# A change to a kernel

A Trainium2 kernel in raw Bass. Each change is traced through the code before it is run; then its result is given, and at the end why.

## The inputs

From the reference program:

~~~python
D_MODEL = 1024
BATCH = 1
SEQ = 512
DEPTH = 1
PLE_DIM = 256
MLA_HEADS = 4
QK_NOPE_DIM = 128
QK_ROPE_DIM = 64
QK_HEAD_DIM = QK_NOPE_DIM + QK_ROPE_DIM
V_HEAD_DIM = 128
Q_LORA_RANK = 256
KV_LORA_RANK = 128
ROPE_THETA = 10000.0
MLA_WIDTH = MLA_HEADS * V_HEAD_DIM
Q_BLOCK = 128
MLSTM_HEADS = 4
MLSTM_HEAD_DIM = 128
MLSTM_WIDTH = MLSTM_HEADS * MLSTM_HEAD_DIM
CONV_WIDTH = 4
CHUNK = 64
D_MIX = MLA_WIDTH + MLSTM_WIDTH
IN_SIZES = (Q_LORA_RANK, KV_LORA_RANK, QK_ROPE_DIM, MLSTM_WIDTH, MLSTM_WIDTH, MLSTM_WIDTH, MLSTM_WIDTH, MLSTM_HEADS, MLSTM_HEADS)
D_IN = sum(IN_SIZES)
D_FF = ((8 * D_MODEL + 3 * 256 - 1) // (3 * 256)) * 256
EPS = 1e-6
DIFF_HEADS = 4
DIFF_HEAD_DIM = 64
DIFF_WIDTH = DIFF_HEADS * 2 * DIFF_HEAD_DIM
FOX_HEADS = 8
FOX_HEAD_DIM = 64
FOX_WIDTH = FOX_HEADS * FOX_HEAD_DIM
MIX_WIDTH = DIFF_WIDTH + FOX_WIDTH
IN_COLS = 3 * DIFF_WIDTH + 3 * FOX_WIDTH + FOX_HEADS
D_FF_2 = 4 * D_MODEL
N_BUCKETS = 32
MAX_DISTANCE = 128
NEG = -1e30
def setup_inputs(seed=0):
    out = dict(first_inputs(seed))
    for name, value in second_inputs(seed + 1).items():
        if name != "x":
            out[name + "_2"] = value
    return out
def setup_inputs(seed=0):
    import zlib
    import numpy as np
    out = dict(_drawn_inputs(seed))
    spreads = {}
    factors = {'q_norm': 4.841,
     'kv_norm': 2.756,
     'conv_b': 14.835,
     'gate_bias_i': 200.0,
     'b_f_2': 48.032,
     'lam_q1_2': 200.0,
     'lam_k1_2': 4.229,
     'lam_q2_2': 120.336,
     'lam_k2_2': 21.592,
     'subln_g_2': 2.743,
     'mlstm_norm': 5.226}
    for name, (base, spread) in spreads.items():
        noise = np.random.default_rng([zlib.crc32(name.encode()), seed]).standard_normal(out[name].shape)
        drawn = base * np.exp(spread * noise) if base else spread * noise
        out[name] = __import__('jax').numpy.asarray(drawn.astype(out[name].dtype))
    for name, factor in factors.items():
        out[name] = (out[name] * factor).astype(out[name].dtype)
    return out
~~~

## The kernel

This version passes the check below. Parts that the changes do not touch are left out, as marked.

~~~python
import math
from contextlib import ExitStack
import numpy as np
import concourse.bass as bass
from concourse import mybir
F32 = mybir.dt.float32
F32R = mybir.dt.float32r
I32 = mybir.dt.int32
ALU = mybir.AluOpType
ACT = mybir.ActivationFunctionType
AXIS_X = mybir.AxisListType.X
P = 128
S = 512
ST = S // P
# ... lines 15 to 18 left out
Q_RANK, KV_RANK, ROPE, NOPE, MLA_V, MLA_H = 256, 128, 64, 128, 128, 4
ML_H, ML_D, ML_W, TAPS = 4, 128, 512, 4
# ... lines 21 to 30 left out
DF_H, DF_D, FX_H, FX_D = 4, 64, 8, 64
# ... lines 32 to 35 left out
DF_SCALE = DF_D ** -0.5
FX_SCALE = FX_D ** -0.5
# ... lines 38 to 45 left out
CONV = [f"m{c}{h}" for h in range(ML_H) for c in "qk"]
# ... lines 47 to 79 left out
NORM_NO, SQ0, ADD0, RSTD0 = {}, {}, {}, {}
# ... lines 81 to 107 left out
ATTN = ["ml", "mla", "df", "fx"]
PASSES = {"first": ("ml", "mla"), "df": ("df",), "fx": ("fx",)}
HEADS = {"ml": ML_H, "mla": MLA_H, "df": DF_H, "fx": FX_H}
PER_UNIT = {"ml": (2, 1), "mla": (1, 1), "df": (2, 2), "fx": (1, 1)}
# ... lines 112 to 126 left out
EXPANDED = list(EXPANSIONS.values())
EXPANSION_SLAB = {key: ("exp0", "exp1", "exp2")[(key in ("kn0", "kn1", "kn2", "kn3", "qn0", "qn1")) + 2 * (key in ("qpe2", "qpe3", "qn2", "qn3"))]
                  for key in EXPANDED}
EXPANSION_BLOCK = {"qpe0": 0, "qpe1": 2, "v0": 4, "v1": 4, "v2": 4, "v3": 4, "kn0": 0, "kn1": 1, "kn2": 2, "kn3": 3, "qn0": 4, "qn1": 6,
# ... lines 131 to 136 stand in the diff
         "df": (halves("dk1", 0, 1) | halves("dq2", 2, 3) | halves("dk2", 4, 5) | halves("dq3", 6, 7) | halves("dk3", 8, 9)
                | halves("fq0", 10, 11) | halves("fk0", 12, 13) | halves("gates2", 14, 15) | halves("fq1", 16, 17) | halves("fk1", 18, 19)),
         "fx": (quarters("fq2", 0) | quarters("fk2", 4) | quarters("fq3", 8) | quarters("fk3", 12)
# ... lines 140 to 160 left out
LAG_EXP, LAG_NORM, LAG_T, LAG_LO, LAG_PV = 1, 2, 3, 4, 5
LAG_HEAD = LAG_PV + ST
# ... lines 163 to 166 left out
MIX_HI, MIX_LO, SET = 0, 8, 16
# ... lines 168 to 171 left out
ML_KEPT, ML_SQ = (4, 5, 6, 7), (12, 13, 14, 11)
# ... lines 173 to 177 left out
    first = SET + 6 * (h % 2)
# ... lines 179 to 191 left out
PROB, MO, TMP, SSUM, SQ, RSTD, NTILES = 0, 4, 8, 10, 11, 13, 14
# ... lines 193 to 202 left out
def at_head(a, step, lag):
    first = 0
    for other in PASSES[a] if a in PASSES else PASSES["first"]:
        if other == a:
            break
        first += HEADS[other]
    h = (step - lag) // ST - first
    return h if step >= lag and (step - lag) % ST == 0 and 0 <= h < HEADS[a] else None
def ml_products(i):
    first = S // 2 if i < ST // 2 else 0
# ... lines 213 to 215 left out
def plan_psum(sem):
    uses, freed = {}, {}
    def use(key, bank, full, free, turns=1, step=0):
        uses[key] = (bank, freed.get(bank), full)
# ... lines 220 to 222 left out
    def split(name):
# ... lines 224 to 228 left out
    def fill(key):
        own = SECOND_FILL_BANK if key in SECOND_FILLS else STAT_BANK
        if key[:2] == "oa":
            m = int(key[2])
            filled = (sem.slab_used, SLAB0["out2a"] + m // 2 + 1) if m % 2 else (sem.part_ready, m // 2 + 1)
            use(key, STAT_BANK, filled, (sem.part_kept, m + 1))
        elif key == "gates2":
            use(key, STAT_BANK, slab(key), (sem.forget_in, 1))
        elif key in EXPANDED:
            n = EXPANDED.index(key)
            filled = slab(EXPANSION_SLAB[key]) if key in LAST_EXPANSION else (sem.expanded, sum(k not in LAST_EXPANSION for k in EXPANDED[:n + 1]))
            use(key, own, filled, (sem.rope_read, 2 + int(key[3])) if key[:3] == "qpe" else split(key))
        elif key == "mlstat":
            use(("stat", "ml"), STAT_BANK, (sem.stat_ready, NORM_NO["ml"] + 1), (sem.ml_mean, 1))
        elif key[:6] == "mlnorm":
            h = int(key[6])
            filled = (sem.spread_ready, NORM_NO["ml"] + 1) if h == ML_H - 1 else (sem.ml_spread, h + 1)
            use(("spread", f"ml{h}"), own, filled, (sem.head_normed, h + 1))
        else:
            use(key, STAT_BANK, slab(key), (sem.projected, PROJECTED.index(key) + 1))
    def attention(g):
        for step in range(units_of(g) + LAG_TAIL):
            if fill_begun(g, step) and fill_begun(g, step) not in SECOND_FILLS:
                fill(fill_begun(g, step))
        for v in range(units_of(g)):
            a, u = unit_at(g, v)
            per, _ = PER_UNIT[a]
            for j in range(per):
                n = SCORE0[a] + per * u + j
                if a == "ml" and j == 1:
                    free = (sem.gated, u + 1)
                else:
                    free = (sem.exp_done, EXP0[a] + PER_UNIT[a][1] * u + j + 1)
                if a != "ml":
                    use(("score", a, u, j), SCORE_BANKS[a][(per * u + j) % len(SCORE_BANKS[a])], (sem.score_ready, n + 1), free)
                elif (u, 1) in ML_SCORES:
                    use(("score", a, u, j), ML_SCORES[u, j], (sem.score_ready, n + 1), free)
                elif j == 0:
                    use(("score", a, u, 0), ML_SCORES[u, 0], (sem.score_ready, n + 1), (sem.gated, u + 1))
                else:
                    uses["score", a, u, 1] = (ML_SCORES[u, 0], None, (sem.score_ready, n + 1))
            n = UNIT0[a] + u
            use(("pT", a, u), PT_BANKS[n % 2], (sem.pT_ready, n + 1), (sem.pT_lo, n + 1))
            if u % ST == ST - 1:
                n = HEAD0[a] + u // ST
                free = {"ml": (sem.sq_done, SQ0["ml"] + u // ST + 1), "df": (sem.ctx_read, u // ST + 1)}
                use(("ctx", a, u // ST), CTX_BANKS[a][u // ST % len(CTX_BANKS[a])], (sem.ctx_ready, (UNIT0[a] + u + 1) // 2), free.get(a, (sem.mix_lo, n + 1)))
    def second_fills(g):
        for step in range(units_of(g)):
            if fill_begun(g, step) in SECOND_FILLS:
                fill(fill_begun(g, step))
    for t in range(ST):
        use(f"mv{t}", t, slab("mv", 3), split(f"mv{t}"))
    stat("attn_pre", sem.rstd_copied, 1)
    use("rg", 4, slab("rg"), (sem.rope_read, 1))
# ... lines 284 to 286 left out
    for n, name in enumerate(DENSE):
# ... lines 288 to 290 left out
        taken = (sem.gate_in, n // 3 + 1) if name[1] == "o" else (sem.conv_in, CONV.index(name) + 1)
        use(name, (1, 2, 3, 5, 6, 0, 1, 2, 3, 0, 6, 5)[n], slab(name), taken)
    use("gate_cols", 4, (sem.gate_cols_ready, 1), (sem.gate_cols_done, 1))
    use("bias", STAT_BANK, (sem.bias_ready, 1), (sem.bias_row, 1))
    attention("first")
# ... lines 296 to 307 left out
        use(("first", "glu", i), i, (sem.group_done, 1), glu_free(i))
# ... lines 309 to 327 left out
    use(("stat", "df"), STAT_BANK, (sem.stat_ready, n + 1), (sem.root_done, n + 1))
    for t in range(ST):
        use(f"fv{t}", (3, 4, 6, 5)[t], slab("fv", 3), split(f"fv{t}"))
    for h in range(DF_H):
        filled = (sem.spread_ready, n + 1) if h == DF_H - 1 else (sem.df_spread, h + 1)
        use(("spread", f"df{h}"), DF_SPREAD_BANKS[h], filled, (sem.head_normed, ML_H + h + 1))
    attention("fx")
    for m in range(KD // 2):
        filled = (sem.slab_used, used_by(OUT2B, m // 2)) if m % 2 else (sem.rest_ready, m // 2 + 1)
        use(("ob", m, 0), m % 2, filled, (sem.out_summed, m + 1))
    for m in range(KD // 2, KD):
        use(("ob", m, 0), (2, 3, 6, 4)[m - KD // 2], (sem.rest_ready, m - KD // 2 + 3), (sem.out_summed, m + 1))
    for m in range(KD // 2, KD):
        filled = (sem.slab_used, used_by(OUT2B, m // 2)) if m % 2 else (sem.rest_ready, m // 2 + 5)
        use(("ob", m, 1), (5, 2, 3, 6)[m - KD // 2], filled, (sem.out_summed, m + 5))
# ... lines 343 to 347 left out
                use(("first", "up", i), (0, 1, 4, 5)[i], (sem.group_done, 2), (sem.relu_done, i + 1))
# ... lines 349 to 362 left out
class Semaphores:
    def __init__(self, new):
# ... lines 365 to 377 left out
        self.sq_done = new("sq_done")
# ... lines 379 to 404 left out
        self.out_gate = new("out_gate")
        self.gate_in = new("gate_in")
# ... lines 407 to 412 left out
        self.pT_hi = new("pT_hi")
        self.pT_lo = new("pT_lo")
        self.ctx_ready = new("ctx_ready")
# ... lines 416 to 421 stand in the diff
        self.pos_loaded = new("pos_loaded")
        self.angle_reduced = new("angle_reduced")
        self.angle_abs = new("angle_abs")
        self.rope_tables = new("rope_tables")
        self.rope_read = new("rope_read")
# ... lines 427 to 469 left out
        self.ctx_read = new("ctx_read")
# ... lines 471 to 473 left out
def build(nc, xT, pT_in, pos_in, cols_in, square_in, onehot_in, relb_in, stream, out):
    scratch = nc.dram_tensor("bias_rows", [DF_H, S], F32, kind="Internal").ap()
    with ExitStack() as ctx:
        def sb(name, shape, dt):
            return ctx.enter_context(nc.sbuf_tensor(name, shape, dt))
# ... lines 479 to 484 left out
        early = nc.alloc_sbuf_tensor_at("early", [P, SET, S], F32, offset=arena_at + -arena_at % 32)
# ... lines 486 to 506 left out
        bank = [ctx.enter_context(nc.psum_tensor(f"bank{n}", [P, S], F32)) for n in range(8)]
        ident = square[:, 0]
        ident_r, mask_r, flip_r = (square_r[:, n] for n in range(3))
        def t(n):
            return tiles[:, n]
        def ar(n):
            return arena[:, n]
        def col(name, n=0):
            return cols[:, COLS[name] + n:COLS[name] + n + 1]
        sem = Semaphores(lambda name: ctx.enter_context(nc.semaphore(name)))
        uses = plan_psum(sem)
# ... lines 518 to 524 left out
        def full(eng, key, it=0, step=0):
            b, _, (filled, value) = uses[key]
            eng.wait_ge(filled, at(value, it, step))
            return bank[b]
# ... lines 529 to 698 left out
        def _(pe):
# ... lines 700 to 784 left out
            def stat(name):
                o = claim(("stat", name))
                if name == "cq":
                    pe.wait_ge(sem.sq_done, SQ0[name] + 2)
# ... lines 789 to 796 left out
                if "post" in name or not ADDS[name]:
                    pe.wait_ge(sem.sq_done, SQ0[name] + SQUARES[name])
# ... lines 799 to 819 left out
            def fx_fill(key, first, end):
# ... lines 821 to 824 left out
                if m == 0 and first == 0:
                    pe.wait_ge(sem.mix_lo, HEAD0["df"] + DF_H)
                if first == 0:
                    claim(key)
                o, slot = bank[uses[key][0]], arrived("out2a", m // 2)
# ... lines 830 to 833 left out
            def attention(g, score, values, fill=projection):
                units, unit0 = units_of(g), UNIT0[PASSES[g][0]]
                for step in range(units + LAG_TAIL):
# ... lines 837 to 853 left out
                    if 0 <= v < units and v % 2:
                        a, n = unit_at(g, v)
                        h, i = n // ST, n % ST
# ... lines 857 to 862 stand in the diff
                            c = PAIR_START[i // 2] + j * 2 * P
                            w = values[a](h, j)
                            if j == i:
# ... lines 866 to 883 left out
            for n in range(WARM):
                pe.matmul(bank[STAT_BANK][:, :], warm.to_broadcast([P, P]), warm.to_broadcast([P, S]), start=True, stop=True)
# ... lines 886 to 891 left out
            pe.matmul(claim("lambda")[:, 0:2], col("one")[0:DF_D].to_broadcast([DF_D, P]), lam_prod[0:DF_D, :], start=True,
# ... lines 893 to 927 left out
            def head_stats(name, squares, done):
                o = claim(("stat", name))
                for h in range(4):
                    pe.wait_ge(sem.sq_done, SQ0[name] + h + 1)
# ... lines 932 to 934 left out
            def head_spread(name, h, done):
                o = claim(("spread", f"{name}{h}"))
                for i in range(ST):
                    factor = rstds[:, RSTD0[name] + h, i:i + 1].to_broadcast([P, P])
# ... lines 939 to 960 left out
                    head_stats("ml", lambda h: early[:, ML_SQ[h]], sem.ml_stat)
                elif key[:6] == "mlnorm":
                    if key == "mlnorm0":
                        pe.wait_ge(sem.rstd_done, NORM_NO["ml"] + 1)
                    head_spread("ml", int(key[6]), sem.ml_spread)
# ... lines 966 to 1102 left out
                head_stats("df", lambda h: t(SQ + h % 2), sem.df_stat)
            def df_spreads():
                pe.wait_ge(sem.rstd_done, NORM_NO["df"] + 1)
                for h in range(DF_H):
                    head_spread("df", h, sem.df_spread)
# ... lines 1108 to 1161 left out
            for half in range(2):
# ... lines 1163 to 1183 left out
                def down(it, tiles_=range(2), half=half):
                    for i in tiles_:
                        o = None
                        for n in range(2):
                            slot = arrived(f"down_{half}", 2 * i + n, it, 4)
                            if n == 0:
                                key = ("down", half, i)
                                free = sem.half_copied if half == 0 else sem.half_added
# ... lines 1192 to 1220 left out
            pe.wait_ge(sem.sq_done, SQ0["mlp_post_2_b"] + 1)
# ... lines 1222 to 1226 left out
        def _(act):
            def slab_hi(s, it=0, step=0):
# ... lines 1229 to 1234 left out
                nc.scalar.activation(w_hi[:, s % 2], raw[:, s % 2], ACT.Copy).then_inc(sem.slab_hi, 1)
            def out_hi(slabs, m):
                slab_hi(slabs[m] - 1)
            def aside_hi(s):
                act.wait_ge(aside_loaded[s % GROUP], (s // GROUP + 1) * 16)
                nc.scalar.activation(aside(s, 0), aside_whole(s), ACT.Copy).then_inc(sem.aside_hi, 1)
            def operand_hi(name, dst, src, scale=1.0):
                nc.scalar.activation(dst, src, ACT.Copy, scale=scale).then_inc(sem.operand_hi, 1)
# ... lines 1243 to 1247 left out
            def root(name, width, eps="eps"):
# ... lines 1249 to 1252 left out
                nc.scalar.activation(roots[:, RSTD0[name], own], sums, ACT.Sqrt, scale=1.0 / width, bias=col(eps)).then_inc(sem.root_done, 1)
            def square_into(name, k, src):
# ... lines 1255 to 1263 left out
                nc.scalar.activation(dst, src, ACT.Square).then_inc(sem.sq_done, 1)
            def pre_hi(r, ready, s, norm=None, gain=None):
                hi = arena if r == 2 else u_hi
                for k in range(KD):
                    ready(k)
                    nc.scalar.activation(hi[:, k], h_sb[:, k], ACT.Copy, scale=col(gain, k) if gain else 1.0).then_inc(sem.u_hi, 1)
# ... lines 1270 to 1275 left out
            def part_hi(name, gain, c, k):
                act.wait_ge(sem.h_done, H0[name] + c * KD + k + 1)
                nc.scalar.activation(u_hi[:, k, PARTS[c]], h_sb[:, k, PARTS[c]], ACT.Copy, scale=col(gain, k)).then_inc(sem.u_hi, 1)
            def pre_hi_by_parts(r, name, norm, gain, between, begun=0):
                for c, part_ in enumerate(PARTS):
                    for k in range(KD):
# ... lines 1282 to 1284 left out
                        if c:
                            nc.scalar.activation(t(k), h_sb[:, k], ACT.Square).then_inc(sem.sq_done, 1)
            def rows_of_factors(name):
                nc.scalar.activation(t(RSTD), full(act, ("spread", name))[:, :], ACT.Copy).then_inc(sem.rstd_copied, 1)
            def tokens_hi(name, dst, norm=None):
                if norm:
# ... lines 1291 to 1299 stand in the diff
                        if a == "mla" and n < 4:
                            act.wait_ge(sem.gated, ML_H * ST - (n == 0))
                            act.wait_ge(sem.pT_ready, unit0 + ML_H * ST - (n < 3))
                        elif a != "ml" and n >= 4:
                            act.wait_ge(sem.pT_ready, unit0 + v - 4 + 1)
                        for j in range(PER_UNIT[a][1]):
                            softmax[a](n, n // ST, n % ST, j)
                    key = fill_ended(g, step - 1)
                    if key and filled and g == "first":
                        filled(key)
                    v = step - LAG_T
                    if 0 <= v < units:
                        a, n = unit_at(g, v)
                        w = (v % ST + 1) * P
                        o = full(act, ("pT", a, n))
                        if unit0 + v >= 4:
                            act.wait_ge(sem.ctx_ready, (unit0 + v) // 2 - 1)
                        nc.scalar.activation(transposed(0, v % ST), by_key_tile(o, w), ACT.Copy).then_inc(sem.pT_hi, 1)
                    if key and filled and g != "first":
                        filled(key)
                    key = fill_begun(g, step)
                    if convert:
                        convert(step)
                    elif key and key[:2] == "oa":
                        if int(key[2]) % 2 == 0:
                            slab_hi(SLAB0["out2a"] + int(key[2]) // 2)
                    elif key:
                        slab_hi(SLAB0[key])
                    head(step)
            def softmax_exp(a):
                def run(n, h, i, j):
                    e = EXP0[a] + PER_UNIT[a][1] * n + j
                    w = (i + 1) * P
                    act.wait_ge(sem.negmax_done, e - ML_H * ST + 1)
                    o = bank[uses[("score", a, n, j)][0]]
                    nc.scalar.activation(tiles[:, PROB + exp_slot(a, n, j), 0:w], o[:, 0:w], ACT.Exp, bias=negmax[:, e:e + 1],
                                         accum_out=rowsum[:, e:e + 1]).then_inc(sem.exp_done, 1)
                return run
            act.dma_start(cols[:], cols_in).then_inc(sem.cols_loaded, 16)
            act.wait_ge(sem.table_zero, 1)
            nc.scalar.activation(root_table[:, :], root_table[:, :], ACT.Exp)
# ... lines 1341 to 1347 left out
            nc.scalar.activation(lam_exp[:, :], full(act, "lambda")[:, 0:2], ACT.Exp).then_inc(sem.lambda_exp, 1)
            act.wait_ge(sem.gate_abs, 1)
            e_row, l_row = tiles[0:ML_H, PROB + 1], tiles[0:ML_H, PROB + 2]
            nc.scalar.activation(e_row, e_row, ACT.Exp, scale=-1.0).then_inc(sem.act_step, 1)
# ... lines 1352 to 1356 left out
            nc.scalar.activation(early[:, COS], early[:, TURNS], ACT.Sin, scale=-1.0, bias=col("half_pi")).then_inc(sem.rope_tables, 1)
            def rank_square(n):
                act.wait_ge(sem.rank_copied, n + 1)
                nc.scalar.activation(early[:, RANK_SQ[n]], early[:, RANK_RAW[n]], ACT.Square).then_inc(sem.sq_done, 1)
# ... lines 1361 to 1378 left out
            def out_gates(*heads):
                for h in heads:
                    act.wait_ge(sem.gate_in, h + 1)
                    nc.scalar.activation(t(MO + h), t(MO + h), ACT.Sigmoid).then_inc(sem.out_gate, 1)
            for i, name in enumerate(DENSE):
# ... lines 1384 to 1388 left out
                if name[1] == "o":
                    if name == "mo2":
                        out_gates(0, 1)
# ... lines 1392 to 1394 left out
                if n == 6:
                    o = full(act, "gate_cols")
                    half = ML_H * ST
                    nc.scalar.activation(neg_m[:, :], o[:, 0:half], ACT.Copy, scale=-1.0)
                    nc.scalar.activation(exp_m[:, :], o[:, half:2 * half], ACT.Copy, scale=-1.0).then_inc(sem.gate_cols_done, 1)
                    nc.scalar.activation(bias_rows, full(act, "bias")[0:DF_H, :], ACT.Copy).then_inc(sem.bias_row, 1)
# ... lines 1401 to 1403 left out
                nc.scalar.activation(conv_tile(n), conv_input(n), ACT.Identity, scale=col("conv_w", (TAPS - 1) * 8 + c),
                                     bias=col("conv_b", c)).then_inc(sem.conv_start, 1)
                if n:
                    convolved(n - 1)
                if n == 2:
                    for k, name in enumerate(("cq0", "cq1", "ckv")):
                        act.wait_ge(sem.rank_scaled, k + 1)
                        operand_hi(name, ar(RANK[k]), early[:, RANK_RAW[k]])
            convolved(7)
            act.wait_ge(sem.gate_cols_done, 1)
            nc.scalar.activation(exp_m[:, :], exp_m[:, :], ACT.Exp).then_inc(sem.least_done, 1)
            def first_filled(key):
                if key[0] == "v":
                    operand_hi(key, u_hi[:, int(key[1])], full(act, key)[:, :])
                elif key[:2] == "kn":
                    operand_hi(key, u_hi[:, 4 + int(key[2])], full(act, key)[:, :])
# ... lines 1420 to 1426 stand in the diff
            def ml_exp(n, h, i, j):
                w = (i + 1) * P
                o = full(act, ("score", "ml", n, 1 if i < ST // 2 else 0))
                if n >= 2:
                    act.wait_ge(sem.gated, n - 1)
                nc.scalar.activation(tiles[:, PROB + exp_slot("ml", n, 0), 0:w], o[:, 0:w], ACT.Exp,
                                     bias=neg_m[:, i * ML_H + h:i * ML_H + h + 1]).then_inc(sem.exp_done, 1)
            def plain_head(a, rows):
                def run(step):
                    h = at_head(a, step, LAG_HEAD)
                    if h is not None:
                        r, tile = rows(h)
# ... lines 1439 to 1461 stand in the diff
                if step in FIRST_CONVERT:
# ... lines 1463 to 1469 stand in the diff
                        slab_hi(SLAB0[name] + slabs * i + n, it, 2 * slabs)
                    o = full(act, (name, i), it, 2 * slabs)
                    m = at(i, it, 2)
                    if not first_turn(it):
                        act.wait_ge(sem.ssum_done, at(ADD0[norm] + i, it, 2))
                    nc.scalar.activation(t(SQ + i), o[:, :], ACT.Square).then_inc(sem.sq_done, 1)
                    nc.scalar.activation(tiles[:, m], o[:, :], ACT.Copy).then_inc(sem.out_copied, 1)
            nc.scalar.activation(root_table[:, :], col("one"), ACT.Sqrt)
            def out1(m, c, part_):
# ... lines 1479 to 1481 left out
                nc.scalar.activation(tiles[:, SQ + m % 2, part_], o[:, part_], ACT.Square).then_inc(sem.sq_done, 1)
                nc.scalar.activation(tiles[:, m, part_], o[:, part_], ACT.Copy).then_inc(sem.out_copied, 1)
# ... lines 1484 to 1503 left out
            def glu(it):
                for i in range(4):
# ... lines 1506 to 1510 left out
                    if i % 2 == 0:
                        act.wait_ge(sem.gate_scaled, at(m + 1, it, 2))
                        nc.scalar.activation(t(TMP + m), t(TMP + m), ACT.Silu).then_inc(sem.silu_done, 1)
                    else:
                        act.wait_ge(sem.hidden_scaled, at(m + 1, it, 2))
                        nc.scalar.activation(arena[:, at(m, it, 2)], t(SQ + m), ACT.Copy).then_inc(sem.hidden_hi, 1)
# ... lines 1517 to 1531 left out
            def gate_hi(k):
                act.wait_ge(sem.h_done, H0["ffn_post"] + k + 1)
                nc.scalar.activation(arena[:, k], h_sb[:, k], ACT.Copy).then_inc(sem.u_hi, 1)
            def keep_projection(*tiles_):
                for n in tiles_:
                    act.wait_ge(sem.y_scaled, Y0["ffn_post"] + n + 1)
                    nc.scalar.activation(t(n), full(act, f"proj{n}")[:, :], ACT.Copy).then_inc(sem.proj_done, 1)
# ... lines 1539 to 1589 left out
            def projected_hi(key):
                n = PROJECTED.index(key)
                scale = {"dq": DF_SCALE, "fq": FX_SCALE}.get(key[:2], 1.0)
# ... lines 1593 to 1728 left out
        def _(dve):
            steps = [0]
            def link(ins):
                steps[0] += 1
                ins.then_inc(sem.dve_step, 1)
                dve.wait_ge(sem.dve_step, steps[0])
            def tt(o, a, b, op):
                return nc.vector.tensor_tensor(o, a, b, op)
            def stt(o, a, s, b, op0, op1, accum_out=None):
                return nc.vector.scalar_tensor_tensor(o, a, s, b, op0, op1, accum_out=accum_out)
# ... lines 1739 to 1776 left out
            def add_all(name):
                for k in range(1, KD):
# ... lines 1779 to 1781 left out
                    tt(t(PROB), t(PROB), t(k), ALU.add).then_inc(sem.ssum_done, 1)
# ... lines 1783 to 1785 left out
            def inverse_root(name):
                n = RSTD0[name]
                dve.wait_ge(sem.root_done, NORM_NO[name] + 1)
                if name not in ("ml", "df"):
                    i = token_tiles(name)
                    own = slice(i[0], i[-1] + 1)
                    nc.vector.reciprocal(rstds[:, n, own], roots[:, n, own]).then_inc(sem.rstd_done, 1)
                    return
                every = rstds[:, n:n + 4].rearrange("p h n -> p (h n)")
                if name == "ml":
                    nc.vector.reciprocal(every, every).then_inc(sem.rstd_done, 1)
                    return
                link(nc.vector.reciprocal(every, every))
                stt(every, every, 1.0 / OVERFLOWS, every, ALU.is_gt, ALU.mult).then_inc(sem.rstd_done, 1)
            def rstd(name):
                return full(dve, ("spread", name))
            def pre_lo(k, r, s, norm=None, gain=None):
                dve.wait_ge(sem.u_hi, U0[r] + k + 1)
                if gain:
                    low(u_lo[:, k], h_sb[:, k], u_hi[:, k], col(gain, k)).then_inc(sem.u_lo, 1)
# ... lines 1806 to 1813 left out
            def post_norm(name, gain, then):
                factor = rstd(name)
                p, done = Y0[name], H0[name]
                dve.wait_ge(sem.out_copied, 2 * KD + 2)
                def scaled(k):
                    if k >= 2:
                        dve.wait_ge(sem.h_done, done + k - 1)
                    stt(t(TMP + k % 2), t(k), col(gain, k), factor[:, :], ALU.mult, ALU.mult).then_inc(sem.y_scaled, 1)
                def added(k):
                    dve.wait_ge(sem.y_scaled, p + k + 1)
                    tt(h_sb[:, k], h_sb[:, k], t(TMP + k % 2), ALU.add).then_inc(sem.h_done, 1)
# ... lines 1825 to 1836 left out
            def post_norm_by_parts(name, gain, r, pre_gain, between):
                for c, part_ in enumerate(PARTS):
                    own = name + "_b" * c
                    factor = rstd(own)
# ... lines 1841 to 1844 left out
                    def scaled(k):
                        if k >= 2:
                            dve.wait_ge(sem.h_done, H0[own] + k - 1)
                        stt(tiles[:, TMP + k % 2, part_], tiles[:, k, part_], col(gain, k), factor[:, part_], ALU.mult, ALU.mult).then_inc(sem.y_scaled, 1)
                    def added(k):
                        dve.wait_ge(sem.y_scaled, Y0[own] + k + 1)
                        tt(h_sb[:, k, part_], h_sb[:, k, part_], tiles[:, TMP + k % 2, part_], ALU.add).then_inc(sem.h_done, 1)
                    def lower(k):
                        dve.wait_ge(sem.u_hi, U0[r] + c * KD + k + 1)
                        low(u_lo[:, k, part_], h_sb[:, k, part_], u_hi[:, k, part_], col(pre_gain, k)).then_inc(sem.u_lo, 1)
# ... lines 1855 to 1861 left out
                    for k in range(2, KD):
                        if k + 1 < KD:
                            scaled(k + 1)
# ... lines 1865 to 1873 stand in the diff
                        normalise[a](n)
                    v = step - LAG_LO
                    if 0 <= v < units:
                        a, n = unit_at(g, v)
                        w = (v % ST + 1) * P
                        dve.wait_ge(sem.pT_hi, unit0 + v + 1)
                        low(transposed(1, v % ST), by_key_tile(bank[uses[("pT", a, n)][0]], w),
                            transposed(0, v % ST)).then_inc(sem.pT_lo, 1)
                    key = fill_ended(g, step - 1)
                    if key and taken:
                        taken(key)
                    if step < units:
                        a, n = unit_at(g, step)
                        if a in maxima:
                            maxima[a](n)
                    if key and split:
                        split(key)
                    key = fill_begun(g, step)
                    if convert:
                        convert(step)
                    elif key and key[:2] == "oa":
                        if int(key[2]) % 2 == 0:
                            slab_lo(SLAB0["out2a"] + int(key[2]) // 2)
                    elif key:
                        slab_lo(SLAB0[key])
                    head(step)
# ... lines 1900 to 1909 left out
            def softmax(a, normalise):
                per = PER_UNIT[a][1]
                def run(v):
# ... lines 1913 to 1915 left out
                    normalise(v, e, (v % ST + 1) * P).then_inc(sem.probs_ready, 1)
# ... lines 1917 to 1924 left out
            def lambda_products():
                dve.wait_ge(sem.cols_loaded, 16)
                c = COLS["lam"]
                tt(lam_prod[0:DF_D, :], cols[0:DF_D, c:c + 2], cols[0:DF_D, c + 2:c + 4], ALU.mult).then_inc(sem.lambda_product, 1)
# ... lines 1929 to 1933 left out
            def rotary_angles():
# ... lines 1935 to 1949 left out
                stt(turns_, ang, -1.0, ang, ALU.mult, ALU.max).then_inc(sem.angle_abs, 1)
# ... lines 1951 to 2011 left out
            def ranks_scaled():
                factor = rstd("cq")
                for n in range(2):
                    stt(early[:, RANK_RAW[n]], early[:, RANK_RAW[n]], col("q_norm", n), factor[:, :], ALU.mult, ALU.mult).then_inc(sem.rank_scaled, 1)
                factor = rstd("ckv")
                stt(early[:, RANK_RAW[2]], early[:, RANK_RAW[2]], col("kv_norm"), factor[:, :], ALU.mult, ALU.mult).then_inc(sem.rank_scaled, 1)
            def out_gate(h):
                tt(t(MO + h), full(dve, f"mo{h}")[:, :], t(RSTD), ALU.mult).then_inc(sem.gate_in, 1)
# ... lines 2020 to 2023 left out
            for i, name in enumerate(DENSE):
# ... lines 2025 to 2037 left out
                tt(o, z[:, :], t(RSTD), ALU.mult).then_inc(sem.conv_in, 1)
# ... lines 2039 to 2054 left out
                elif n == 2:
                    for k, name in enumerate(("cq0", "cq1", "ckv")):
                        operand_lo(name, ar(RANK_LOW[k]), early[:, RANK_RAW[k]], ar(RANK[k]))
            dve.wait_ge(sem.gate_cols_done, 1)
            def qpe_taken(key):
# ... lines 2060 to 2062 left out
                tt(t(TMP + swapped), full(dve, key)[:, :], early[:, SIN if swapped else COS], ALU.mult).then_inc(sem.rope_read, 1)
                if swapped:
                    dve.wait_ge(sem.rope_read, 3 + 2 * n)
                    tt(t(TMP), t(TMP), t(TMP + 1), ALU.add).then_inc(sem.rope_added, 1)
            def first_taken(key):
                if key[:3] == "qpe":
                    qpe_taken(key)
                elif key == "mlstat":
                    every = rstds[:, RSTD0["ml"]:RSTD0["ml"] + ML_H].rearrange("p h n -> p (h n)")
                    stt(every, full(dve, ("stat", "ml"))[:, 0:ML_H * ST], 1.0 / ML_D, guard, ALU.mult, ALU.add).then_inc(sem.ml_mean, 1)
# ... lines 2073 to 2075 left out
            def first_split(key):
                if key[0] == "v":
                    operand_lo(key, u_lo[:, int(key[1])], bank[uses[key][0]][:, :], u_hi[:, int(key[1])])
                elif key[:2] == "kn":
                    operand_lo(key, u_lo[:, 4 + int(key[2])], bank[uses[key][0]][:, :], u_hi[:, 4 + int(key[2])])
                elif key[:2] == "qn":
                    split_bank(key, QH + int(key[2]), QL + int(key[2]), MLA_SCALE)
            def ml_gate(v):
# ... lines 2084 to 2089 left out
                    dve.wait_ge(sem.pT_ready, UNIT0["ml"] + v - 1)
                p = tiles[:, PROB + prob_slot("ml", v), 0:w]
                stt(p, o[:, ml_products(i)], 1.0, tiles[:, PROB + exp_slot("ml", v, 0), 0:w], ALU.mult, ALU.mult,
                    accum_out=rowsum[:, e:e + 1]).then_inc(sem.gated, 1)
            def mix_low(a, h, r, tile, src):
                dve.wait_ge(sem.mix_hi, HEAD0[a] + h + 1)
                low(arena[r, MIX_LO + tile], src, arena[r, MIX_HI + tile]).then_inc(sem.mix_lo, 1)
            def ml_normed(h):
# ... lines 2098 to 2106 stand in the diff
                    if h is not None:
                        r, tile = rows_of(h)
                        mix_low(a, h, r, tile, bank[uses[("ctx", a, h)][0]][r, :])
                return run
            mla_head = plain_head("mla", lambda h: (slice(0, P), h))
            guard = neg_m[:, 0:ML_H * ST]
            def ml_guard():
                dve.wait_ge(sem.least_done, 1)
                dve.wait_ge(sem.gated, ML_H * ST)
                dve.wait_ge(sem.exp_done, EXP0["ml"] + ML_H * ST)
                by_head = guard.rearrange("p (h i) -> p h i", i=ST)
                sums = rowsum[:, EXP0["ml"]:EXP0["ml"] + ML_H * ST].rearrange("p (h i) -> p h i", i=ST)
                least = exp_m[:, :].rearrange("p (i h) -> p h i", h=ML_H)
# ... lines 2120 to 2128 stand in the diff
                    stacked_lo(f"qpe{n}", both, both, t(TMP), MLA_SCALE, swap=True)
                h = step - ML_SPREAD - 2
# ... lines 2131 to 2137 stand in the diff
                if step in FIRST_CONVERT:
                    slab_lo(SLAB0[FIRST_CONVERT[step]])
# ... lines 2140 to 2146 stand in the diff
                        slab_lo(SLAB0[name] + slabs * i + n, it, 2 * slabs)
                    add_square(norm, i, it, 2, before=1 + i)
            dve.wait_ge(sem.bias_stored, 16)
# ... lines 2150 to 2172 left out
            def glu(it):
                for i in range(4):
# ... lines 2175 to 2183 left out
                    if i % 2 == 0:
                        if not first_turn(it):
                            dve.wait_ge(sem.hidden_lo, at(m - 1, it, 2))
                        tt(t(TMP + m), o[:, :], t(RSTD), ALU.mult).then_inc(sem.gate_scaled, 1)
                    else:
                        tt(t(SQ + m), o[:, :], t(RSTD), ALU.mult).then_inc(sem.up_scaled, 1)
                        dve.wait_ge(sem.up_scaled, at(m + 1, it, 2))
                        dve.wait_ge(sem.silu_done, at(m + 1, it, 2))
                        tt(t(SQ + m), t(SQ + m), t(TMP + m), ALU.mult).then_inc(sem.hidden_scaled, 1)
# ... lines 2193 to 2216 left out
            def next_lo(k):
                dve.wait_ge(sem.u_hi, U0[3] + k + 1)
                low(u_lo[:, k], h_sb[:, k], u_hi[:, k], col("ln_attn_pre_2", k)).then_inc(sem.u_lo, 1)
            def ple(m):
                gate = t(TMP + m % 2)
                dve.wait_ge(sem.ple_sigmoid, m + 1)
                tt(gate, gate, t(m), ALU.mult).then_inc(sem.ple_scaled, 1)
                dve.wait_ge(sem.ple_scaled, m + 1)
                tt(h_sb[:, m], h_sb[:, m], gate, ALU.add).then_inc(sem.h_done, 1)
# ... lines 2226 to 2255 left out
            def projected_lo(key):
                scale = {"dq": DF_SCALE, "fq": FX_SCALE}.get(key[:2], 1.0)
# ... lines 2258 to 2274 left out
                p0, p1 = (tiles[:, PROB + exp_slot("df", v, j), 0:w] for j in range(2))
# ... lines 2276 to 2314 left out
            def df_normed(h):
                factor = full(dve, ("spread", f"df{h}"))
# ... lines 2317 to 2322 left out
                    dve.wait_ge(sem.mix_lo, HEAD0["df"] + h + 1)
# ... lines 2324 to 2432 left out
            for c, (name, part_) in enumerate((("mlp_post_2", EARLY), ("mlp_post_2_b", LATE))):
                factor = rstd(name)
# ... lines 2435 to 2453 left out
def pack(i):
# ... lines 2455 to 2464 left out
    uq, ukv, head, head_kv = i["w_uq"], i["w_ukv"], NOPE + ROPE, NOPE + MLA_V
# ... lines 2466 to 2473 left out
    o, first = each_tile(i["w_out"], 0, D), by_group(np.concatenate(gate_up[:GROUP], axis=1))
# ... lines 2475 to 2492 left out
    first = by_group(i["w_up_2"])
# ... lines 2494 to 2496 left out
        first = GROUP * P if half == 0 else FF2 // 2
# ... lines 2498 to 2560 left out
~~~

## The check

Each version is built for the chip and then run in the instruction-level simulator with its race detector on. The run must end, and the outputs must be finite and agree with the reference within bounds. A version can fail by a data race, a semaphore race, a deadlock, NaN or inf, wrong values, a read of memory that it has not written, or a refusal by the build. The simulator fills memory that was never written with NaN and refuses most reads of bytes that still belong to an earlier tile.

## Change 1, to the kernel above

~~~diff
--- before.py
+++ after.py
@@ -131,6 +131,7 @@
                    "qpe2": 0, "qpe3": 2, "qn2": 4, "qn3": 6}
 LAST_EXPANSION = ("v3", "kn3", "qn3")
 ML_STAT, ML_SPREAD = 24, 26
+GATE_EXP = {4: 2, 10: 3}
 FILLS = {"first": ({step: (key, 0, KD) for step, key in EXPANSIONS.items()}
                    | {ML_STAT: ("mlstat", 0, KD)} | {ML_SPREAD + h: (f"mlnorm{h}", 0, KD) for h in range(ML_H)}
                    | {32: ("out1_0", 4, 6), 33: ("out1_0", 6, 8), 34: ("out1_1", 4, 6), 35: ("out1_1", 6, 8)}),
@@ -416,6 +417,8 @@
         self.ctx_scaled = new("ctx_scaled")
         self.head_normed = new("head_normed")
         self.mix_hi = new("mix_hi")
+        self.ml_kept = new("ml_kept")
+        self.out_exp = new("out_exp")
         self.mix_lo = new("mix_lo")
         self.rank_copied = new("rank_copied")
         self.rank_scaled = new("rank_scaled")
@@ -857,6 +860,8 @@
                         b, before, _ = uses[("ctx", a, h)]
                         if i == 1 and before:
                             pe.wait_ge(*before)
+                        if i == 1 and (a == "ml" and h or a == "mla" and h == 0):
+                            pe.wait_ge(sem.ml_kept, h if a == "ml" else ML_H)
                         pe.wait_ge(sem.pT_lo, unit0 + v + 1)
                         both, alone = bank[b][:, (i - 1) * P:(i + 1) * P], bank[b][:, i * P:(i + 1) * P]
                         for j in (0, i, *range(1, i)):
@@ -1291,9 +1296,11 @@
                     act.wait_ge(sem.rstd_done, NORM_NO[norm] + 1)
                 for i in range(ST):
                     operand_hi(None, ar(dst + i), full(act, f"{name}{i}")[:, :], rstds[:, RSTD0[norm], i:i + 1] if norm else 1.0)
-            def attention(g, softmax, head, filled=None, convert=None):
+            def attention(g, softmax, head, filled=None, convert=None, contexts=None):
                 units, unit0 = units_of(g), UNIT0[PASSES[g][0]]
                 for step in range(units + LAG_TAIL):
+                    if contexts:
+                        contexts(step)
                     v = step - LAG_EXP
                     if 0 <= v < units:
                         a, n = unit_at(g, v)
@@ -1420,7 +1427,6 @@
                 elif key[:2] == "qn":
                     operand_hi(key, ar(QH + int(key[2])), full(act, key)[:, :], MLA_SCALE)
                 elif key == "mlstat":
-                    out_gates(2, 3)
                     all_roots = roots[:, RSTD0["ml"]:RSTD0["ml"] + ML_H].rearrange("p h n -> p (h n)")
                     act.wait_ge(sem.ml_mean, 1)
                     nc.scalar.activation(all_roots, all_roots, ACT.Sqrt).then_inc(sem.root_done, 1)
@@ -1439,23 +1445,24 @@
                         nc.scalar.activation(arena[r, MIX_HI + tile], full(act, ("ctx", a, h))[r, :], ACT.Copy).then_inc(sem.mix_hi, 1)
                 return run
             mla_head = plain_head("mla", lambda h: (slice(0, P), h))
+            def first_contexts(step):
+                h = at_head("ml", step, LAG_HEAD)
+                if h is not None:
+                    nc.scalar.activation(early[:, ML_SQ[h]], full(act, ("ctx", "ml", h))[:, :], ACT.Square).then_inc(sem.sq_done, 1)
+                mla_head(step)
             def first_head(step):
                 if step in ROTARY_SPLIT:
                     n = ROTARY_SPLIT[step]
                     act.wait_ge(sem.rope_added, 2 + n)
                     stacked_hi(f"qpe{n}", A_QPE[2 * n:2 * n + 2], t(TMP), MLA_SCALE)
-                h = at_head("ml", step, LAG_HEAD)
-                if h is not None:
-                    o = full(act, ("ctx", "ml", h))
-                    if h == ML_H - 1:
-                        act.wait_ge(sem.rope_read, 2 + 3)
-                    nc.scalar.activation(early[:, ML_KEPT[h]], o[:, :], ACT.Copy)
-                    nc.scalar.activation(early[:, ML_SQ[h]], o[:, :], ACT.Square).then_inc(sem.sq_done, 1)
+                if step in GATE_EXP:
+                    h = GATE_EXP[step]
+                    act.wait_ge(sem.gate_in, h + 1)
+                    nc.scalar.activation(t(MO + h), t(MO + h), ACT.Exp, scale=-1.0).then_inc(sem.out_exp, 1)
                 h = step - ML_SPREAD - 2
                 if 0 <= h < ML_H:
                     act.wait_ge(sem.head_normed, h + 1)
                     nc.scalar.activation(ar(MIX_HI + 4 + h), t(TMP + h % 2), ACT.Copy).then_inc(sem.ml_hi, 1)
-                mla_head(step)
                 if step == ASIDE_HI:
                     aside_hi(FIRST["glu"][0])
             def first_convert(step):
@@ -1463,7 +1470,7 @@
                     slab_hi(SLAB0[FIRST_CONVERT[step]])
                 elif step == SECOND_OUT:
                     out_hi(OUT1, 1)
-            attention("first", {"ml": ml_exp, "mla": softmax_exp("mla")}, first_head, first_filled, first_convert)
+            attention("first", {"ml": ml_exp, "mla": softmax_exp("mla")}, first_head, first_filled, first_convert, first_contexts)
             def copy_and_square(name, norm, slabs, it):
                 for i in range(2):
                     for n in range(slabs):
@@ -1865,9 +1872,11 @@
                         added(k)
                         lower(k - 1)
                     lower(KD - 1)
-            def attention(g, normalise, maxima, head, taken, split=None, convert=None):
+            def attention(g, normalise, maxima, head, taken, split=None, convert=None, contexts=None):
                 units, unit0 = units_of(g), UNIT0[PASSES[g][0]]
                 for step in range(units + LAG_TAIL):
+                    if contexts:
+                        contexts(step)
                     v = step - LAG_NORM
                     if 0 <= v < units:
                         a, n = unit_at(g, v)
@@ -2098,9 +2107,8 @@
                 if h >= 2:
                     dve.wait_ge(sem.ml_lo, h - 1)
                 factor = full(dve, ("spread", f"ml{h}"))
-                link(stt(t(TMP + h % 2), early[:, ML_KEPT[h]], col("mlstm_norm", h), factor[:, :], ALU.mult, ALU.mult))
-                dve.wait_ge(sem.out_gate, h + 1)
-                tt(t(TMP + h % 2), t(TMP + h % 2), t(MO + h), ALU.mult).then_inc(sem.head_normed, 1)
+                dve.wait_ge(sem.ml_kept, h + 1)
+                tt(t(TMP + h % 2), early[:, ML_KEPT[h]], factor[:, :], ALU.mult).then_inc(sem.head_normed, 1)
             def plain_head(a, rows_of):
                 def run(step):
                     h = at_head(a, step, LAG_HEAD)
@@ -2120,9 +2128,21 @@
                 link(stt(by_head, sums, -1.0, least, ALU.mult, ALU.max))
                 link(stt(by_head, by_head, SMALLEST, sums, ALU.max, ALU.max))
                 link(stt(guard, guard, EPS, guard, ALU.mult, ALU.mult))
+            def first_contexts(step):
+                h = at_head("ml", step, LAG_HEAD)
+                if h is not None:
+                    o = full(dve, ("ctx", "ml", h))
+                    dve.wait_ge(sem.out_gate, h + 1)
+                    stt(early[:, ML_KEPT[h]], o[:, :], col("mlstm_norm", h), t(MO + h), ALU.mult, ALU.mult).then_inc(sem.ml_kept, 1)
+                mla_head(step)
             def first_head(step):
                 if step == ML_STAT - 3:
                     ml_guard()
+                if step - 1 in GATE_EXP:
+                    h = GATE_EXP[step - 1]
+                    dve.wait_ge(sem.out_exp, h - 1)
+                    link(nc.vector.tensor_scalar(t(MO + h), t(MO + h), 1.0, None, ALU.add))
+                    nc.vector.reciprocal(t(MO + h), t(MO + h)).then_inc(sem.out_gate, 1)
                 if step in ROTARY_SPLIT:
                     n = ROTARY_SPLIT[step]
                     both = A_QPE[2 * n:2 * n + 2]
@@ -2131,7 +2151,6 @@
                 if 0 <= h < ML_H:
                     dve.wait_ge(sem.ml_hi, h + 1)
                     low(ar(MIX_LO + 4 + h), t(TMP + h % 2), ar(MIX_HI + 4 + h)).then_inc(sem.ml_lo, 1)
-                mla_head(step)
                 if step == ASIDE_LO:
                     aside_lo(FIRST["glu"][0])
             def first_convert(step):
@@ -2140,7 +2159,7 @@
                 elif step == SECOND_OUT:
                     out_lo(OUT1, 1)
             attention("first", {"ml": ml_gate, "mla": softmax("mla", one_softmax("mla"))}, {"mla": row_maxima("mla")}, first_head, first_taken,
-                      first_split, first_convert)
+                      first_split, first_convert, first_contexts)
             def sum_squares(name, norm, slabs, it):
                 for i in range(2):
                     for n in range(slabs):
~~~

### Trace

1. Hunks, in order.
- `GATE_EXP = {4: 2, 10: 3}`: new step table for heads 2 and 3.
- Semaphores `ml_kept` and `out_exp` added.
- PE: before a context's first matmul, a wait on `ml_kept`.
- ACT `attention`: a `contexts(step)` hook at the start of each step.
- ACT `first_filled`: `out_gates(2, 3)` removed from "mlstat".
- ACT: `first_contexts` squares the "ml" context bank into `early[:, ML_SQ[h]]`. The Copy into `ML_KEPT` and the `rope_read` wait go. `mla_head` moves to the step's start. Exp of `t(MO + h)` is added.
- DVE `attention`: the same hook.
- DVE `ml_normed`: one multiply instead of two, with a wait on `ml_kept`.
- DVE `first_contexts`: reads the context bank, `mlstm_norm` and `t(MO + h)`, and writes `ML_KEPT`. `first_head` adds 1 and takes the reciprocal. `mla_head` moves as well.
- Both `attention("first", ...)` calls pass the hook.

2. Gate values. Heads 0 and 1 keep `out_gates(0, 1)`. Head 2 at ACT step 4 waits `gate_in >= 3`, and head 3 at step 10 waits `gate_in >= 4`. The plan `(sem.gate_in, n // 3 + 1)` counts one increment per "mo" projection, all four in the `DENSE` loop before attention. DVE steps 5 and 11 wait `out_exp >= h - 1`, which is 1 and 2. The add is followed by `link`, so the reciprocal reads a finished sum. The result is 1/(1+exp(-x)), the sigmoid. The operands are fp32 SBUF tiles, legal on both engines. A very negative x gives a reciprocal of 0 in the limit; no printed line makes x that large. This closes.

3. Does `out_gate`, now raised by ACT twice and DVE twice, admit a wait met by the wrong increment? ACT issues its two sigmoids before the Exp that raises `out_exp`, and the Trainium skill's PSUM page states that the ScalarE queue is strict FIFO. DVE raises 3 only after `out_exp >= 1`, and 4 after `out_exp >= 2`. The waits come at steps 9, 13, 17 and 21 for values 1 to 4. At step 9 the count already stands at 3, with both sigmoids behind it. Heads 2 and 3 wait for 3 and 4, the two reciprocals. The order of the increments is fixed, so this closes.

4. Deadlock. `LAG_HEAD` = 5 + 4 = 9, so DVE keeps head h at step 9 + 4h. PE starts context h at unit 4h + 1, step 4h + 6. For h = 1, PE at step 10 waits `ml_kept >= 1`, raised at DVE step 9. That DVE step needs the context finished at PE step 8 and `out_gate >= 1`. For h = 3, PE at step 18 needs 3, raised at DVE step 17. For "mla" head 0, PE at step 22 needs 4, raised at DVE step 21. ACT's square at its step 9 also needs only PE step 8, whose unit 3 needs `pT_lo` from DVE step 7. No cycle appears.

5. Is a context bank overwritten while DVE still reads it? `before` on a reused bank carries `sq_done`, which covers only ACT. The new PE wait covers DVE: heads 1 to 3 wait for all earlier keeps, and "mla" head 0 waits for all four. Write against read closes on `pe.wait_ge(sem.ml_kept, h if a == "ml" else ML_H)`.

6. Math and `ML_KEPT`. Before: context × norm × factor × gate. Now: context × norm × gate, then × factor. The squares still come from the raw context, so the statistic is the same. `stt` has one PSUM tensor, one SBUF tensor and a pointer scalar, which keeps the one-PSUM-input limit. `ml_normed` waits `ml_kept >= h + 1`, so the same-engine read is fenced.

7. The removed `act.wait_ge(sem.rope_read, 2 + 3)` guarded head 3's two destinations, `early` tiles 7 and 11. `qpe_taken` reads COS and SIN on DVE. If the guarded tile is 7, the writer is now DVE itself, and the order depends on the step at which `qpe3` is taken; if it is 11, ACT writes it without that wait. The COS and SIN numbers and the `EXPANSIONS` steps are left out. No finding is taken from this place.

8. Who reads the "ml" context bank now, and in what order? ACT: `nc.scalar.activation(early[:, ML_SQ[h]], full(act, ("ctx", "ml", h))[:, :], ACT.Square)`. DVE: `o = full(dve, ("ctx", "ml", h))`, then `stt(early[:, ML_KEPT[h]], o[:, :], ...)`. Both take `bank[b]`, all 128 partitions and all 512 columns. Both are released by the same `ctx_ready` count: with `UNIT0` = 0 for "ml", head 0 needs (3 + 1) // 2 = 2.

9. Does anything put one read after the other? ACT does not wait for `ml_kept`. DVE waits for `ctx_ready` and `out_gate >= h + 1`, not for `sq_done`. For head 0 at step 9, `out_gate` is already 3 from DVE's own step 5. For head 1 at step 13 and head 2 at step 17 the gates are likewise finished, the last at DVE step 11. The engines' previous steps fence only earlier work. So when PE raises `ctx_ready`, both full-bank reads may run together, once per head.

10. Are two reads harmless here? The Trainium skill's PSUM page says two engines on one bank and quadrant at once collide, reads against reads included, with ScalarE against VectorE measured: the chip raises an error and the readers mostly get wrong data. The version before had ACT do both the Copy and the Square, so one queue separated them. Printed shared banks elsewhere are ordered: `mix_low` waits `mix_hi` before reading a context after ACT, and the pT split waits `pT_hi`. The question does not close; the two reads are an unordered bank conflict. Whether the detector counts a read pair cannot be settled from these lines.

11. The moved `mla_head` keeps its pair ordered: ACT copies and raises `mix_hi`, then DVE waits for it. Head 0 comes at step 9 + 16 = 25, after PE step 24. This closes.

12. Weighing: gate arithmetic, counters, PE progress and bank reuse hold. The rotary wait stays open on unseen numbers. The fault met first is the context bank read by ACT and DVE with only the common `ctx_ready` ahead of them, first at head 0. The forecast is a PSUM bank conflict reported as a race. The main doubt is whether the detector lets two reads pass.

Verdict before the run: it fails with a data race (chance of passing: 45 in 100).

### Result

The version failed with a data race.

~~~text
PsumBankConflict: PSUM bank conflict (core 0): DVE READ(bank5) and the earlier Activation READ(bank5) both use PSUM bank 5, partitions 0-31, and nothing orders them: the earlier instruction is Activation instruction #113 and engine DVE is only synchronized with Activation instructions through #111.
Prior Instruction I-6528 : ACT Activation wait:S[ctx_ready]>=2 out=[dt.float32@early_50_set+6144:[[8192, 128], [1, 512]]] in=[dt.float32@bank5_set:[[512, 128], [1, 512]], 0, 1, 0] func=ActivationFunctionType.Square  update:S[sq_done]++1
Current Instruction I-8486 : DVE TensorScalarPtr wait:S[out_gate]>=1 out=[dt.float32@early_50_set+2048:[[8192, 128], [1, 512]]] in=[dt.float32@bank5_set:[[512, 128], [1, 512]], dt.float32@cols_set+67:[[138, 128], [1, 1]], dt.float32@tiles_set+2048:[[7168, 128], [1, 512]]] op0=AluOpType.mult reverse0=False op1=AluOpType.mult reverse1=False apply_transpose=False is_tensor_scalar_addr=False is_scalar_tensor_tensor=True is_tensor_tensor_scan=False negate_second_output=False  update:S[ml_kept]++1
~~~

## Trying a fix

Steps 8 to 10 found it. The earlier instruction, Activation #113, is head 0's Square of bank5 behind ctx_ready >= 2; the current DVE read of bank5 raises ml_kept. DVE is synchronized with Activation only through #111. One engine must wait for the other's read.

~~~diff
--- before.py
+++ after.py
@@ -1449,4 +1449,5 @@
                 h = at_head("ml", step, LAG_HEAD)
                 if h is not None:
+                    act.wait_ge(sem.ml_kept, h + 1)
                     nc.scalar.activation(early[:, ML_SQ[h]], full(act, ("ctx", "ml", h))[:, :], ACT.Square).then_inc(sem.sq_done, 1)
                 mla_head(step)
~~~

Each Square now follows DVE's keep of the same head, so all four read pairs are ordered. DVE's keep at the start of its step needs only earlier ACT steps, so no cycle appears. The wait for ml_kept >= 4 also puts head 3's write to early tile 11 behind DVE's rotary reads of earlier steps. The remaining risk is a rotary read taken at step 21 or later, whose numbers are left out, or another hidden fault. Chance of passing: 82 in 100.

The patched version passed the check.

The run confirms that the added `ml_kept` wait clears the conflict and leads to no deadlock; the patched version was not run on a chip. It cures the fault, since all four Squares now follow DVE's read of their bank. ScalarE's queue now also waits behind DVE's keep and its gate, which gives up no allowed overlap of those two reads. No other unordered pair shows in the printed lines. The pass does not show the left-out rotary steps.

## Why change 1 failed

Any two engines that access one PSUM bank and quadrant need an order between them, two reads included; the Trainium skill's PSUM page states it. Before the change ACT alone read each "ml" context bank, a Copy and then a Square on one queue, and that queue kept the two reads apart.

A chip would be exposed too: that page measured overlapping ScalarE and VectorE reads of one bank and quadrant raising `PSUM_COLLISION` with mostly wrong data.

The trace in hindsight. The forecast was right, by the right cause. Steps 8 to 10 decided it and hold; the trace had not named bank 5. The result settles the doubt of steps 10 and 12: the detector does count a pair of reads. Step 7 rested on left-out COS and SIN numbers; the patched version does not restore the removed `rope_read` wait, and it passed the simulator, but its new wait also orders ScalarE's write to tile 11, so the pass does not show whether change 1 alone was safe there. Step 2's closing on large gate inputs rested on no printed bound; the patched version leaves that arithmetic alone, and it passed too.

To carry over. When a change leaves two engines accessing one PSUM bank and quadrant, look for a wait, direct or through other waits, that orders the two accesses, even if both only read; sharing the producer's wait leaves them free to collide.
